# A change to a kernel

A Trainium2 kernel in raw Bass. Each change is traced through the code before it is run; then its result is given, and at the end why.

## The inputs

From the reference program:

~~~python
D_MODEL = 1024
BATCH = 1
SEQ = 512
DEPTH = 2
CHUNK = 64
N_META = 16
Q_BLOCK = 128
N_MIXERS = 3
NEG_INF = -1e30
REL_BUCKETS = 32
REL_MAX_DIST = 128
REL_HEADS = 16
D_FF = 2816
A_HEADS = 8
A_HD = 64
A_VD = 2 * A_HD
B_HEADS = 16
B_Q_RANK = 256
B_KV_RANK = 256
B_VD = 64
IDX_HEADS = 8
IDX_DIM = 64
TOPK_MAX = 256
C_Q_HEADS = 16
C_KV_HEADS = 2
C_GROUP = C_Q_HEADS // C_KV_HEADS
C_HD = 64
WINDOW = 128
WINDOW_CHUNKS = -(-WINDOW // CHUNK)
C_BEHIND = WINDOW_CHUNKS * CHUNK
DEPTH_2 = 1
HEAD_DIM = 64
ATTN_PATTERNS = ((128, 1), (512, 4), (2048, 16))
N_PATTERNS = 3
HEADS_PER_PATTERN = 4
N_ATTN_HEADS = N_PATTERNS * HEADS_PER_PATTERN
ATTN_WIDTH = N_ATTN_HEADS * HEAD_DIM
ATTN_OUT_WIDTH = HEADS_PER_PATTERN * HEAD_DIM
N_KEYS = ATTN_PATTERNS[0][0] // ATTN_PATTERNS[0][1] + 1
REL_MAX_DIST_2 = 2048
SSM_GROUP = 16
SSM_STATE = 64
SSM_WIDTH = 512
SSM_GROUPS = SSM_WIDTH // SSM_GROUP
DT_MIN = 1e-3
DT_MAX = 1e-1
MEM_LEN = 256
XATTN_HEADS = 4
XATTN_HEAD_DIM = 128
def setup_inputs(seed=0):
    out = dict(first_inputs(seed))
    for name, value in second_inputs(seed + 1).items():
        if name != "x":
            out[name + "_2"] = value
    return out
def setup_inputs(seed=0):
    import zlib
    import numpy as np
    out = dict(_drawn_inputs(seed))
    spreads = {}
    factors = {'a_lambda': 3.415,
     'b_q_norm': 8.0,
     'ffn1_norm_2': 8.0,
     'mix_norm_2': 8.0,
     'ssm_a_re_2': 64.0,
     'ssm_a_im_2': 35.472,
     'ssm_log_dt_2': 41.12,
     'ssm_b_re_2': 52.808,
     'ssm_b_im_2': 50.616,
     'ssm_c_re_2': 51.896,
     'ssm_c_im_2': 50.04,
     'mem_norm_2': 8.0,
     'ffn2_norm_2': 24.288,
     'final_norm_2': 7.944,
     'rel_table_2': 3.618}
    for name, (base, spread) in spreads.items():
        noise = np.random.default_rng([zlib.crc32(name.encode()), seed]).standard_normal(out[name].shape)
        drawn = base * np.exp(spread * noise) if base else spread * noise
        out[name] = __import__('jax').numpy.asarray(drawn.astype(out[name].dtype))
    for name, factor in factors.items():
        out[name] = (out[name] * factor).astype(out[name].dtype)
    return out
~~~

## The kernel

This version passes the check below. Parts that the changes do not touch are left out, as marked.

~~~python
import math
from contextlib import ExitStack
import numpy as np
import concourse.bass as bass
from concourse import mybir
F32 = mybir.dt.float32
F32R = mybir.dt.float32r
I32 = mybir.dt.int32
ALU = mybir.AluOpType
ACT = mybir.ActivationFunctionType
AX = mybir.AxisListType
P = 128
D = 1024
KC = D // P
META = 16
SEQ = 512
TOK = META + SEQ
# ... lines 18 to 20 left out
HEADS = 16
BUCKETS = 32
QT = SEQ // P
A_HEADS = 8
# ... lines 25 to 32 left out
STATE = 64
GROUPS = 32
SC = GROUPS * STATE // P
# ... lines 36 to 38 left out
BIAS_LEN = TOK + P - 1
# ... lines 40 to 45 left out
def build(nc, x_t, meta_t, mem_t, bias_onehot, dil_onehot, rel_bias, dil_table, gains, wi, wo, w_out,
# ... lines 47 to 49 left out
    with top:
        def sb(ctx, name, shape, dt=F32):
            return ctx.enter_context(nc.sbuf_tensor(name, shape, dt))
# ... lines 53 to 57 left out
                def _(pool):
                    for s in retired:
                        pool.sem_clear(s)
                    for s in got:
                        pool.sem_inc(s, 1)
# ... lines 63 to 65 left out
        acc = top.enter_context(nc.psum_tensor("acc", [P, 8, 512], F32))
        h = sb(top, "h", [P, KC, TOK])
        ident = sb(top, "ident", [P, P])
        ones = sb(top, "ones", [P, P])
        ones64 = sb(top, "ones64", [P, P])
        gain = sb(top, "gain", [P, 11, KC])
        eps_t = sb(top, "eps_t", [P, 1])
# ... lines 73 to 81 left out
            table = sb(st, "table", [BUCKETS, HEADS])
# ... lines 83 to 114 left out
                def _(pool):
                    pool.memset(ones[:, :], 1.0)
                    pool.memset(eps_t[:, :], EPS)
                    pool.memset(ident[:, :], 0.0).then_inc(zeroed, 1)
                    pool.wait_ge(zeroed, 2)
                    pool.affine_select(out=ident[:, :], in_=ident[:, :], compare_op=ALU.not_equal, fill=1.0,
                                       base=0, pattern=[[-1, P]], channel_multiplier=1)
# ... lines 122 to 144 left out
        def norm_stage(g, tag, src, at, n, dst, chunks=KC):
# ... lines 146 to 148 left out
                rstd = sb(st, tag + "rstd", [P, n])
# ... lines 150 to 164 left out
                    def _(pe):
                        for c in range(chunks):
                            pe.wait_ge(squared, 1 + c + 1)
                            for b, (a, w) in enumerate(pieces):
                                last = pe.matmul(acc[:, b, 0:w], ones[:, :], sq[:, c % 2, a:a + w],
                                                 start=c == 0, stop=c == chunks - 1)
                            last.then_inc(summed, 1)
                    @block.vector
                    def _(dve):
                        dve.wait_ge(rooted, 2)
                        dve.reciprocal(rstd[:, :], std[:, :])
                        dve.drain()
                        for c in range(chunks):
                            dve.scalar_tensor_tensor(dst[:, c, :], src[:, c, at:at + n], gain[:, g, c:c + 1],
                                                     rstd[:, :], ALU.mult, ALU.mult)
# ... lines 180 to 194 left out
                rstd = sb(st, tag + "rstd", [P, n])
# ... lines 196 to 418 left out
        def diff_stage():
            tiles = [META_TILE] + REAL_TILES
            NT = len(tiles)
# ... lines 422 to 550 left out
        def diff_heads(st, qk_all, v_all, bw, c_bw, nlam, o_nat, ssq, tiles, NT):
# ... lines 552 to 563 left out
            BANK = 512
# ... lines 565 to 646 left out
                    def squares(g, hd, s, t):
                        act.wait_ge(o_part, 1 + g + 1)
                        act.activation(junk[:, s, :], o_nat[:, t, bass.ds(P * hd, P)], ACT.Square,
                                       accum_out=ssq[:, bass.ds(g, 1)])
# ... lines 651 to 732 left out
                def _(act):
                    act.activation(std[:, :], ssq[:, :], ACT.Sqrt, scale=1.0 / P, bias=eps_t[:, :]
                                   ).then_inc(rooted, 1)
                    for hd in range(A_HEADS):
                        act.wait_ge(turned, 1 + hd + 1)
                        act.activation(o[:, hd, META:], acc[:, 2 * (hd % 2), :], ACT.Copy, scale=g_sub[:, :])
                        act.activation(o[:, hd, 0:META], acc[:, 2 * (hd % 2) + 1, 0:META], ACT.Copy,
                                       scale=g_sub[:, :]).then_inc(taken, 1)
# ... lines 741 to 788 left out
        def latents(st, xn, qn, ckv, ckv_t, g_lat, kidx, widx, qidx, bw, c_bw):
# ... lines 790 to 809 left out
            with nc.Block() as block:
                @block.sync
                def _(sp):
                    sp.dma_start(g_lat[:, :, :], b_gains).then_inc(landed, 16)
                    sp.dma_start(w[:, :, :], b_in.rearrange("c p n -> p c n")).then_inc(landed, 16)
                    sp.dma_start(w_i[:, :], b_idx).then_inc(landed, 16)
                    sp.dma_start(w_q[:, :], b_qidx).then_inc(landed, 16)
                    load_bias(sp, bw, c_bw)
# ... lines 818 to 863 left out
                def _(act):
                    for n, (c, bank, toks, rows) in enumerate(raw):
                        act.wait_ge(proj, 1 + n + 1)
                        cut = split_tokens(toks)
                        src = acc[0:rows, bank:bank + len(cut), 0:toks // len(cut)]
                        act.activation(folded(of(n, c, toks), toks), src, ACT.Copy)
                        act.activation(folded(sq[0:rows, n, 0:toks], toks), src, ACT.Square).then_inc(squared, 1)
                    for n, (bank, toks, rows, width) in enumerate(
# ... lines 872 to 874 left out
                        act.activation(folded(std[0:rows, n, 0:toks], toks),
                                       acc[0:rows, bank:bank + len(cut), 0:toks // len(cut)], ACT.Sqrt,
                                       scale=1.0 / width, bias=eps_t[0:rows, :]).then_inc(rooted, 1)
# ... lines 878 to 885 left out
                def _(dve):
# ... lines 887 to 891 left out
                    for n, (toks, rows) in enumerate(((SEQ, P), (TOK, P), (TOK, 64))):
# ... lines 893 to 895 left out
                        if n < 2:
                            to = (qn, ckv)[n]
# ... lines 898 to 925 left out
                def _(act):
                    for n, (i, hd) in enumerate(jobs):
                        keys = META + (i + 1) * P
                        act.wait_ge(scored, 1 + n + 1)
                        if n >= 2:
                            act.wait_ge(added, 1 + n - 1)
                        act.activation(act_r[:, n % 2, 0:keys], flat[:, 1024 * (n % 4):1024 * (n % 4) + keys],
                                       ACT.Relu, scale=64 ** -0.5).then_inc(relued, 1)
# ... lines 934 to 961 left out
        def latent_queries(st, qn, g_lat, q_all):
# ... lines 963 to 965 left out
            rstd = sb(st, "q_rstd", [P, 2, SEQ])
            w0, w1, proj, squared, summed, rooted, normed = sems(
                st, "q_w0 q_w1 q_proj q_squared q_summed q_rooted q_normed")
            landed = [w0, w1]
            with nc.Block() as block:
# ... lines 971 to 1008 left out
                def _(act):
                    def squares(i, u):
                        act.wait_ge(proj, 1 + 2 * i + u + 1)
                        act.activation(sq[:, u, :, :], acc[:, 2 * u:2 * u + 2, :], ACT.Square).then_inc(squared, 1)
                    def root(i, u, first=False):
# ... lines 1014 to 1016 left out
                        act.activation(std[:, u, :], acc[:, 4 + u, :], ACT.Sqrt, scale=1.0 / RANK,
                                       bias=eps_t[:, :]).then_inc(rooted, 1)
# ... lines 1019 to 1043 left out
        def latent_heads(st, q_all, ckv, ckv_t, mb, mix, bw, c_bw):
# ... lines 1045 to 1060 left out
            BANK = 512
            tiles = REAL_TILES
            NT = len(tiles)
            NH = B_HEADS // 2
            with nc.Block() as block:
                @block.sync
                def _(sp):
                    sp.dma_start(uv_all[:, :, :], b_uv.rearrange("h p n -> p h n")).then_inc(c_uv, 16)
# ... lines 1069 to 1084 left out
                def _(pe):
# ... lines 1086 to 1102 left out
                    def head(i, u, first=False, final=False):
                        hd = 2 * i + u
                        for t in range(NT):
# ... lines 1106 to 1113 left out
                            last.then_inc(turned, 1)
# ... lines 1115 to 1140 left out
                def _(act):
                    def exps(g, t):
                        keys = tiles[t][2]
                        act.wait_ge(logits, 1 + g + 1)
                        act.activation(e[:, t % 2, 0:keys], lg[:, t % 2, 0:keys], ACT.Exp,
                                       bias=nmx[:, t % 2:t % 2 + 1], accum_out=den[:, t % 2:t % 2 + 1]
                                       ).then_inc(expd, 1)
                    def store(g, i, u, t):
                        act.wait_ge(up_mm, 1 + g + 1)
                        act.activation(mix[64 * u:64 * u + 64, bass.ds(i, 1), t * P:(t + 1) * P].rearrange(
                            "p a c -> p (a c)"), acc[0:64, 2 + t % 2, 2 * P:3 * P], ACT.Copy).then_inc(up_ev, 1)
                    def head(i, u, first=False, final=False):
                        for t in range(NT):
                            g, keys = NT * (2 * i + u) + t, tiles[t][2]
                            full, rest = keys // P, keys % P
                            act.wait_ge(turned, 1 + g + 1)
# ... lines 1157 to 1160 left out
                            act.activation(pt[0:rest, t % 2, full, :], flat[0:rest, full * P:(full + 1) * P],
                                           ACT.Copy).then_inc(pt_ready, 1)
# ... lines 1163 to 1218 left out
                        head(i, 1)
                    head(NH - 1, 0)
                    head(NH - 1, 1, final=True)
                    take(NT * B_HEADS - 1, NT - 1)
        def mixer_stage():
            with ExitStack() as st:
                m = sb(st, "m_merged", [P, KC, SEQ])
# ... lines 1226 to 1237 stand in the diff
                        memory_stage(s2, xn, xa)
                    with ExitStack() as s2:
# ... lines 1240 to 1391 stand in the diff
                    pool.wait_ge(shape, 2)
                    pool.affine_select(out=groups[:, :], in_=groups[:, :], compare_op=ALU.is_ge, fill=0.0, base=0,
                                       pattern=[[-16, 8]], channel_multiplier=1).then_inc(shape, 1)
# ... lines 1395 to 1439 stand in the diff
                        dve.tensor_tensor(v[:, to, :], v[:, x, :], v[:, y, :], op)
                        dve.drain()
                    def ts(to, x, s1, op1, s2=None, op2=ALU.bypass):
                        if s2 is None:
                            dve.tensor_scalar(v[:, to, :], v[:, x, :], s1, None, op1)
                        else:
                            dve.tensor_scalar(v[:, to, :], v[:, x, :], s1, s2, op1, op2)
                        dve.drain()
                    def stt(to, x, s, y, op1, op2):
                        dve.scalar_tensor_tensor(v[:, to, :], v[:, x, :], s, v[:, y, :], op1, op2)
                        dve.drain()
                    def rounded(to, x, times):
                        ts(to, x, times, ALU.mult)
                        ts(to, to, ROUND, ALU.add)
                        ts(to, to, ROUND, ALU.subtract)
                    def exact_exp(to, x):
# ... lines 1456 to 1458 left out
                        stt(R, K, -0.693359375, T0, ALU.mult, ALU.add)
                        stt(R, K, 2.12194440e-4, R, ALU.mult, ALU.add)
                        ts(Q, R, 1.0 / math.factorial(10), ALU.mult)
                        for n in range(9, 0, -1):
                            stt(Q, Q, 1.0 / math.factorial(n), R, ALU.add, ALU.mult)
                        ts(K, K, 127.0, ALU.add, 8388608.0, ALU.mult)
                        dve.tensor_copy(ki[:, :], v[:, K, :])
                        dve.drain()
# ... lines 1467 to 1474 stand in the diff
                        last = dve.tensor_scalar(c_wide[:, :, :, n * 64:(n + 1) * 64].rearrange("p r c s -> p (r c) s"),
# ... lines 1476 to 1506 stand in the diff
                    dve.tensor_tensor(v[:, T1, :], v[:, NI, :], a[:, 1, :], ALU.mult)
                    dve.tensor_tensor(v[:, T2, :], v[:, NI, :], a[:, 0, :], ALU.mult)
                    dve.tensor_tensor(v[:, T3, :], v[:, NR, :], a[:, 1, :], ALU.mult)
                    dve.drain()
                    tt(C_RE, T0, T1, ALU.add)
                    tt(C_IM, T2, T3, ALU.subtract)
                    tt(C_RE, C_RE, DEN, ALU.mult)
                    tt(C_IM, C_IM, DEN, ALU.mult)
                    cr = v[:, C_RE, :].unsqueeze(2).to_broadcast([P, SC, 16])
                    ci = v[:, C_IM, :].unsqueeze(2).to_broadcast([P, SC, 16])
                    for r, op in ((0, ALU.subtract), (1, ALU.add)):
                        dve.tensor_tensor(bbar[:, r, :, :], b_in_[:, r, :, :], cr, ALU.mult)
                        dve.tensor_tensor(bpart[:, :, :], b_in_[:, 1 - r, :, :], ci, ALU.mult)
                        dve.drain()
                        dve.tensor_tensor(bbar[:, r, :, :], bbar[:, r, :, :], bpart[:, :, :], op)
# ... lines 1522 to 1537 stand in the diff
            bd = sb(st, "d_bd", [P, SLOTS, NEAR + 2 * P])
            q = sb(st, "d_q", [64, 3, SEQ])
            k_ = sb(st, "d_k", [64, 3, SEQ])
            v0 = sb(st, "d_v0", [P, 4, 64])
            v12 = sb(st, "d_v12", [P, 4, P])
            lg = sb(st, "d_lg", [P, 2, SEQ + 2 * P])
# ... lines 1544 to 1548 left out
            (c_bd, w0, w1, proj, q_ready, k_ready, v_ready, scored, logits, expd, weighed, turned, pt_ready,
             pv_mm, o_part) = sems(
# ... lines 1551 to 1554 left out
            BANK, WIDE = 512, SEQ + 2 * P
            with nc.Block() as block:
# ... lines 1557 to 1572 left out
                def _(pe):
                    def scores(hd, c):
                        cs = slice(c, SEQ, 4)
# ... lines 1576 to 1580 left out
                    with pe.Fori(0, SLOTS // 2) as i:
                        for s in range(2):
# ... lines 1583 to 1607 left out
                            for c in range(4):
# ... lines 1609 to 1616 left out
                                last.then_inc(turned, 1)
# ... lines 1618 to 1626 left out
                def _(act):
                    def exps(hd, c):
                        act.wait_ge(logits, 1 + 4 * hd + c + 1)
                        if c >= 2:
                            act.wait_ge(turned, 1 + 4 * hd + c - 1)
                        act.activation(e[:, c % 2, :], lg[:, c % 2, :], ACT.Exp, bias=nmx[:, c % 2:c % 2 + 1],
                                       accum_out=den[:, c % 2:c % 2 + 1]).then_inc(expd, 1)
                    with act.Fori(0, SLOTS) as hd:
# ... lines 1635 to 1640 left out
                        act.activation(v12[:, :, :].rearrange("p j c -> p (j c)"), acc[:, 4, :],
                                       ACT.Copy).then_inc(v_ready, 1)
                        exps(hd, 0)
                        for c in range(4):
                            if c < 3:
                                exps(hd, c + 1)
                            act.wait_ge(turned, 1 + 4 * hd + c + 1)
                            act.wait_ge(pv_mm, 1 + 4 * hd + c)
                            act.activation(pt[:, :, :].rearrange("p j c -> p (j c)"), flat[:, 0:WIDE],
                                           ACT.Copy).then_inc(pt_ready, 1)
# ... lines 1651 to 1691 left out
        def memory_stage(st, xn, xa):
# ... lines 1693 to 1703 left out
            (c_mem, landed, proj, ready, scored, maxed, expd, weighed, turned, pt_ready, pv_mm, o_part) = sems(
# ... lines 1705 to 1709 left out
                def _(sp):
                    sp.dma_start(mem[:, :, :], mem_t).then_inc(c_mem, 16)
                    sp.wait_ge(c_mem, 17)
# ... lines 1713 to 1715 left out
                def _(sp):
                    sp.dma_start(w[:, :, :].rearrange("p s n -> p (s n)"), x_qkv[0]).then_inc(landed, 16)
                    with sp.Fori(1, 4) as hd:
                        sp.wait_ge(proj, 1 + 3 * hd)
                        sp.dma_start(w[:, :, :].rearrange("p s n -> p (s n)"),
                                     x_qkv[bass.ds(hd, 1)].rearrange("a p n -> p (a n)")).then_inc(landed, 16)
# ... lines 1722 to 1805 left out
        def merge_stage(st, gates, yg, at_, xa, m):
# ... lines 1807 to 1811 left out
            part = sb(st, "g_part", [P, 3, SEQ])
            w0, w1, mm, gated, used, merged = sems(st, "g_w0 g_w1 g_mm g_gated g_used g_merged")
            landed = [w0, w1]
            GLU = 1
            with nc.Block() as block:
# ... lines 1817 to 1852 left out
                def _(dve):
                    dve.sem_inc(used, 3)
                    dve.sem_inc(merged, 1)
                    with dve.Fori(0, KC // 2) as i:
                        for b in range(2):
                            c = 2 * i + b
                            gate = gates[:, bass.ds(3 * c, 3), :]
# ... lines 1860 to 1888 left out
                def _(sp):
                    sp.dma_start(out, y[:, :, :]).then_inc(done, 16)
                    sp.wait_ge(done, 17)
                    sp.wait_ge(bias_there, 16)
                    sp.wait_ge(dil_there, 48)
# ... lines 1894 to 1910 left out
    bias = one_hot(two_sided_bucket(rel), np.ones(BIAS_LEN, bool), BUCKETS)
# ... lines 1912 to 1962 left out
    s_u = tiles(w2, [span(c * P, P) for c in range(4)])
    st = lambda v: v.reshape(SC, P).T
# ... lines 1965 to 1982 left out
    gate_w = tiles(w2, [span(g0 + s * D + c * P, P) for c in range(KC) for s in range(3)])
# ... lines 1984 to 2008 left out
~~~

## The check

Each version is built for the chip and then run in the instruction-level simulator with its race detector on. The run must end, and the outputs must be finite and agree with the reference within bounds. A version can fail by a data race, a semaphore race, a deadlock, NaN or inf, wrong values, a read of memory that it has not written, or a refusal by the build. The simulator fills memory that was never written with NaN and refuses most reads of bytes that still belong to an earlier tile.

## Change 1, to the kernel above

~~~diff
--- before.py
+++ after.py
@@ -1226,12 +1226,11 @@
                 with ExitStack() as s1:
                     xn = sb(s1, "m_xn", [P, KC, SEQ])
                     yg = sb(s1, "m_yg", [P, 4, SEQ])
+                    gates = sb(s1, "m_gates", [P, 3 * KC, SEQ])
+                    with ExitStack() as s2:
+                        scan_stage(s2, xn, yg, gates)
                     at_ = sb(s1, "m_at", [P, 2, SEQ])
                     xa = sb(s1, "m_xa", [P, 4, SEQ])
-                    gates = sb(s1, "m_gates", [P, 3 * KC, SEQ])
-                    norm_stage(7, "m_n_", h, META, SEQ, dst=xn)
-                    with ExitStack() as s2:
-                        scan_stage(s2, xn, yg, gates)
                     with ExitStack() as s2:
                         dilated_stage(s2, xn, at_)
                     with ExitStack() as s2:
@@ -1240,152 +1239,62 @@
                         merge_stage(s2, gates, yg, at_, xa, m)
                 project_stage(w_out[2], "m_p_", m, META, SEQ)
         def scan_stage(st, xn, yg, gates):
-            STEPS = (SEQ - 1).bit_length()
-            PAD = SEQ // 2
+            LEVELS = (SEQ - 1).bit_length()
+            FINE = 32
+            COARSE = SEQ // FINE
+            ROUND = 1.5 * 2 ** 23
+            (DT, X, K, R, Q, Z, MAG, ANG, SIN, HALF, COS, NR, NI, DEN, C_RE, C_IM, T0, T1, T2, T3) = range(20)
+            GATES = 3 * KC
+            GATE_BANK = (6, 7)
+            EARLY = 3
             u = sb(st, "s_u_t", [P, 4, SEQ])
             b_t = sb(st, "s_b_t", [P, 2, 4, P])
             c_t = sb(st, "s_c_t", [P, 2, SC, P])
-            pw = sb(st, "s_pw", [P, STEPS, 3, SC])
             d = sb(st, "s_dt", [P, 4])
-            with ExitStack() as s2:
-                scan_operands(s2, xn, u, b_t, c_t, pw, d, STEPS)
-            xa = sb(st, "s_xa", [P, 2, 2, PAD + SEQ])
-            xb = sb(st, "s_xb", [P, 2, 2, PAD + SEQ])
             gw = sb(st, "s_gw", [P, 3, KC * P])
-            bu_mm, bu_ready, scanned, y_mm, y_pre, gw0, gw1, gw2, gate_mm, gated = sems(
-                st, "s_bu_mm s_bu_ready s_scanned s_y_mm s_y_pre s_gw0 s_gw1 s_gw2 s_gate_mm s_gated")
-            gate_landed = [gw0, gw1, gw2]
-            GATE_BANK = (6, 7, 6)
-            with nc.Block() as block:
-                @block.sync
-                def _(sp):
-                    for k in range(3):
-                        sp.dma_start(gw[:, k, :], gate_w[k]).then_inc(gate_landed[k], 16)
-                    with sp.Fori(1, KC) as i:
-                        for k in range(3):
-                            sp.wait_ge(gate_mm, 1 + 3 * i + k - 2)
-                            sp.dma_start(gw[:, k, :], gate_w[bass.ds(3 * i + k, 1)].rearrange("a p n -> p (a n)")
-                                         ).then_inc(gate_landed[k], 16)
-                @block.tensor
-                def _(pe):
-                    def inputs(s):
-                        c, j = s // 4, s % 4
-                        js = slice(32 * j, 32 * j + 32)
-                        if s >= 2:
-                            pe.wait_ge(bu_ready, 1 + s - 1)
-                        for r in range(2):
-                            last = pe.matmul(acc[:, 2 * (s % 2) + r, :], b_t[js, r, c, :], u[js, c, :],
-                                             start=True, stop=True)
-                        last.then_inc(bu_mm, 1)
-                    def gate(n):
-                        k = n % 3
-                        pe.wait_ge(gate_landed[k], 1 + 16 * (n // 3 + 1))
-                        if n >= 3:
-                            pe.wait_ge(gated, 1 + n - (0, 2, 1)[k])
-                        elif n == 2:
-                            pe.wait_ge(gated, 2)
-                        for j in range(KC):
-                            last = pe.matmul(acc[:, GATE_BANK[k], :], gw[:, k, j * P:(j + 1) * P], xn[:, j, :],
-                                             start=j == 0, stop=j == KC - 1)
-                        last.then_inc(gate_mm, 1)
-                    inputs(0)
-                    inputs(1)
-                    for s in range(SC):
-                        for n in ((3 * s // 2,), (3 * (s // 2) + 1, 3 * (s // 2) + 2))[s % 2]:
-                            gate(n)
-                        pe.wait_ge(scanned, 1 + s + 2)
-                        if s % 4 == 0 and s >= 8:
-                            pe.wait_ge(y_pre, 1 + s // 4 - 1)
-                        for r in range(2):
-                            last = pe.matmul(acc[:, 4 + s // 4 % 2, :], c_t[:, r, s, :], xb[:, s % 2, r, PAD:],
-                                             start=s % 4 == 0 and r == 0, stop=s % 4 == 3 and r == 1)
-                        last.then_inc(y_mm, 1)
-                        if s + 2 < SC:
-                            inputs(s + 2)
-                @block.scalar
-                def _(act):
-                    def take_inputs(i, j, first=False):
-                        act.wait_ge(bu_mm, 1 + 2 * i + j + 1)
-                        if not first:
-                            act.wait_ge(scanned, 1 + 2 * i + j)
-                        act.activation(xa[:, j, :, PAD:], acc[:, 2 * j:2 * j + 2, :], ACT.Copy).then_inc(bu_ready, 1)
-                    def gate(i, k):
-                        act.wait_ge(gate_mm, 1 + 3 * i + k + 1)
-                        act.activation(gates[:, bass.ds(3 * i + k, 1), :].rearrange("p a c -> p (a c)"),
-                                       acc[:, GATE_BANK[k], :], ACT.Sigmoid).then_inc(gated, 1)
-                    take_inputs(0, 0, True)
-                    take_inputs(0, 1, True)
-                    with act.Fori(0, KC - 1) as i:
-                        gate(i, 0)
-                        take_inputs(i + 1, 0)
-                        gate(i, 1)
-                        gate(i, 2)
-                        take_inputs(i + 1, 1)
-                    for k in range(3):
-                        gate(KC - 1, k)
-                    for c in range(4):
-                        act.wait_ge(y_pre, 1 + c + 1)
-                        act.activation(yg[:, c, :], yg[:, c, :], ACT.Gelu_apprx_tanh)
-                @block.vector
-                def _(dve):
-                    dve.memset(xa[:, :, :, 0:PAD], 0.0)
-                    dve.memset(xb[:, :, :, 0:PAD], 0.0)
-                    dve.sem_inc(scanned, 1)
-                    dve.sem_inc(y_mm, 1)
-                    dve.drain()
-                    def chunk(c, bank):
-                        for j in range(4):
-                            s = 4 * c + j
-                            dve.wait_ge(bu_ready, 1 + s + 1)
-                            dve.wait_ge(y_mm, 1 + s)
-                            for k in range(STEPS):
-                                src, dst = (xa, xb)[k % 2], (xb, xa)[k % 2]
-                                back = PAD - (1 << k)
-                                pw_k = [pw[:, k, n, bass.ds(s, 1)] for n in range(3)]
-                                old = [src[:, j % 2, r, back:back + SEQ] for r in range(2)]
-                                now = [src[:, j % 2, r, PAD:] for r in range(2)]
-                                new = [dst[:, j % 2, r, PAD:] for r in range(2)]
-                                dve.scalar_tensor_tensor(new[0], old[1], pw_k[2], now[0], ALU.mult, ALU.add)
-                                dve.scalar_tensor_tensor(new[1], old[0], pw_k[1], now[1], ALU.mult, ALU.add)
-                                dve.drain()
-                                dve.scalar_tensor_tensor(new[0], old[0], pw_k[0], new[0], ALU.mult, ALU.add)
-                                last = dve.scalar_tensor_tensor(new[1], old[1], pw_k[0], new[1],
-                                                                ALU.mult, ALU.add)
-                                if k == STEPS - 1:
-                                    last.then_inc(scanned, 1)
-                                dve.drain()
-                        dve.wait_ge(y_mm, 1 + 4 * c + 5)
-                        cs = bass.ds(c, 1)
-                        dve.scalar_tensor_tensor(yg[:, cs, :].rearrange("p a c -> p (a c)"),
-                                                 u[:, cs, :].rearrange("p a c -> p (a c)"), d[:, cs],
-                                                 acc[:, bank, :], ALU.mult, ALU.add).then_inc(y_pre, 1)
-                    with dve.Fori(0, 2) as i:
-                        chunk(2 * i, 4)
-                        chunk(2 * i + 1, 5)
-        def scan_operands(st, xn, u, b_t, c_t, pw, d, STEPS):
             w = sb(st, "s_w", [P, 4, KC * P])
+            work = sb(st, "s_work", [P, 10, SEQ])
             a = sb(st, "s_a_in", [P, 3, SC])
             b_in_ = sb(st, "s_b_in", [P, 2, SC, 16])
             c_in_ = sb(st, "s_c_in", [P, 2, 4, STATE])
             bbar = sb(st, "s_bbar", [P, 2, SC, 16])
             bpart = sb(st, "s_bpart", [P, SC, 16])
             b_wide = sb(st, "s_b_wide", [P, 2, SC, 32])
-            c_wide = sb(st, "s_c_wide", [P, 2, 4, 512])
             groups = sb(st, "s_groups", [P, 8])
             v = sb(st, "s_v", [P, 20, SC])
             ki = sb(st, "s_ki", [P, SC], I32)
-            c_in, u_mm, b_wid, c_wid, turned, taken, ang, sins, shape = sems(
-                st, "s_c_load s_u_mm s_b_wid s_c_wid s_turned s_taken s_ang s_sins s_shape")
-            ROUND = 1.5 * 2 ** 23
-            (DT, X, K, R, Q, Z, MAG, ANG, SIN, HALF, COS, NR, NI, DEN, C_RE, C_IM, T0, T1, T2, T3) = range(20)
+            phase = sb(st, "s_phase", [P, LEVELS, 2, SC])
+            fine = sb(st, "s_fine", [P, 2, SC, FINE])
+            coarse = sb(st, "s_coarse", [P, 2, SC, COARSE])
+            spare = sb(st, "s_spare", [P, SEQ])
+            rstd = spare
+            nsq = work[:, 8:10, :]
+            c_wide = work[:, 0:8, :].rearrange("p (r c) s -> p r c s", r=2)
+            part = work[:, 0:4, :]
+            z = work[:, 4:6, :]
+            xs = work[:, 6:10, :].rearrange("p (j r) t -> p j r t", j=2)
+            turns = w[:, 0:3, :].rearrange("p k (r t) -> p k r t", r=2)
+            (c_in, u_there, gw0, gw1, gw2, sq_a, sq_d, summed, rooted, normed, u_mm, u_ready, b_wid, c_wid, b_turned,
+             c_turned, b_taken, c_taken, ang, sins, shape, phased, spun, rotated, bu_mm, bu_free, scanned, y_mm, y_pre,
+             gate_mm, gated, steady) = sems(
+                st, " ".join("s_" + s for s in
+                             "c_in u_there gw0 gw1 gw2 sq_a sq_d summed rooted normed u_mm u_ready b_wid c_wid b_turned "
+                             "c_turned b_taken c_taken ang sins shape phased spun rotated bu_mm bu_free scanned y_mm "
+                             "y_pre gate_mm gated steady".split()))
+            gate_there = [gw0, gw1, gw2]
+            at_step = [[n for n in range(EARLY, GATES) if (n - EARLY) * SC // (GATES - EARLY) == s] for s in range(SC)]
             with nc.Block() as block:
                 @block.sync
                 def _(sp):
+                    sp.dma_start(w[:, :, :], s_u.rearrange("c p n -> p c n")).then_inc(u_there, 16)
                     sp.dma_start(a[:, :, :], s_a).then_inc(c_in, 16)
                     sp.dma_start(b_in_[:, :, :, :], s_b).then_inc(c_in, 16)
                     sp.dma_start(c_in_[:, :, :, :], s_c).then_inc(c_in, 16)
                     sp.dma_start(d[:, :], s_d).then_inc(c_in, 16)
-                    sp.dma_start(w[:, :, :], s_u.rearrange("c p n -> p c n")).then_inc(c_in, 16)
+                    for n in range(GATES):
+                        if n >= 3:
+                            sp.wait_ge(gate_mm, 1 + n - 2)
+                        sp.dma_start(gw[:, n % 3, :], gate_w[n]).then_inc(gate_there[n % 3], 16)
                 @block.gpsimd
                 def _(pool):
                     pool.memset(groups[:, :], 1.0).then_inc(shape, 1)
@@ -1395,45 +1304,143 @@
                     pool.wait_ge(shape, 3)
                     pool.affine_select(out=groups[:, :], in_=groups[:, :], compare_op=ALU.is_ge, fill=0.0, base=15,
                                        pattern=[[16, 8]], channel_multiplier=-1).then_inc(shape, 1)
+                    for table in (fine, coarse):
+                        pool.memset(table[:, 0, :, 0:1], 1.0)
+                        pool.memset(table[:, 1, :, 0:1], 0.0)
+                    pool.drain()
+                    def double(table, k, n):
+                        def by(r):
+                            return phase[:, k, r, :].unsqueeze(2).to_broadcast([P, SC, n])
+                        t = spare[:, 0:SC * n].rearrange("p (s n) -> p s n", s=SC)
+                        for r, x, y, op in ((0, 0, 1, ALU.subtract), (1, 1, 0, ALU.add)):
+                            pool.tensor_tensor(table[:, r, :, n:2 * n], table[:, 0, :, 0:n], by(x), ALU.mult)
+                            pool.tensor_tensor(t, table[:, 1, :, 0:n], by(y), ALU.mult)
+                            pool.drain()
+                            pool.tensor_tensor(table[:, r, :, n:2 * n], table[:, r, :, n:2 * n], t, op)
+                            pool.drain()
+                    pool.wait_ge(phased, 2)
+                    for k in range(LEVELS):
+                        if 1 << k < FINE:
+                            double(fine, k, 1 << k)
+                        else:
+                            double(coarse, k, (1 << k) // FINE)
+                    pool.wait_ge(u_mm, 5)
+                    t = spare[:, :].rearrange("p (a b) -> p a b", a=COARSE)
+                    for s in range(SC):
+                        if s >= 3:
+                            pool.wait_ge(rotated, 1 + s - 2)
+                        def slow(r):
+                            return coarse[:, r, s, :].unsqueeze(2).to_broadcast([P, COARSE, FINE])
+                        def fast(r):
+                            return fine[:, r, s, :].unsqueeze(1).to_broadcast([P, COARSE, FINE])
+                        for r, x, y, op in ((0, 0, 1, ALU.subtract), (1, 1, 0, ALU.add)):
+                            to = turns[:, s % 3, r, :].rearrange("p (a b) -> p a b", a=COARSE)
+                            pool.tensor_tensor(to, slow(0), fast(x), ALU.mult)
+                            pool.tensor_tensor(t, slow(1), fast(y), ALU.mult)
+                            pool.drain()
+                            last = pool.tensor_tensor(to, to, t, op)
+                            if r == 0:
+                                pool.drain()
+                        last.then_inc(spun, 1)
+                        pool.drain()
                 @block.tensor
                 def _(pe):
-                    pe.wait_ge(c_in, 81)
+                    for c in range(KC):
+                        pe.wait_ge((sq_a, sq_d)[c % 2], 1 + c // 2 + 1)
+                        last = pe.matmul(acc[:, 4, :], ones[:, :], nsq[:, c % 2, :], start=c == 0, stop=c == KC - 1)
+                        last.then_inc(summed, 1)
+                    pe.wait_ge(u_there, 17)
                     for c in range(4):
                         for k in range(KC):
+                            if c == 0:
+                                pe.wait_ge(normed, 1 + k + 1)
                             last = pe.matmul(acc[:, c, :], w[:, c, k * P:(k + 1) * P], xn[:, k, :],
                                              start=k == 0, stop=k == KC - 1)
                         last.then_inc(u_mm, 1)
+                    def gate(n):
+                        pe.wait_ge(gate_there[n % 3], 1 + 16 * (n // 3 + 1))
+                        if n >= 2:
+                            pe.wait_ge(gated, 1 + n - 1)
+                        for k in range(KC):
+                            last = pe.matmul(acc[:, GATE_BANK[n % 2], :], gw[:, n % 3, k * P:(k + 1) * P], xn[:, k, :],
+                                             start=k == 0, stop=k == KC - 1)
+                        last.then_inc(gate_mm, 1)
+                    for n in range(EARLY):
+                        gate(n)
                     pe.wait_ge(b_wid, 2)
+                    pe.wait_ge(rooted, 2)
                     for r in range(2):
                         for c in range(4):
                             last = pe.transpose(acc[:, 4 + r, c * P:(c + 1) * P],
                                                 b_wide[:, r, 4 * c:4 * c + 4, :].rearrange("p s c -> p (s c)"),
                                                 ident[:, :])
-                    last.then_inc(turned, 1)
+                    last.then_inc(b_turned, 1)
                     pe.wait_ge(c_wid, 2)
-                    for r in range(2):
-                        for c in range(4):
-                            n = 4 * r + c
-                            if n >= 2:
-                                pe.wait_ge(taken, 1 + n - 1)
-                            for j in range(4):
-                                last = pe.transpose(acc[:, 6 + n % 2, j * P:(j + 1) * P],
-                                                    c_wide[:, r, c, j * P:(j + 1) * P], ident[:, :])
-                            last.then_inc(turned, 1)
+                    pe.wait_ge(u_ready, 5)
+                    for n in range(8):
+                        if n >= 2:
+                            pe.wait_ge(c_taken, 1 + n - 1)
+                        for j in range(4):
+                            last = pe.transpose(acc[:, 2 + n % 2, j * P:(j + 1) * P],
+                                                c_wide[:, n // 4, n % 4, j * P:(j + 1) * P], ident[:, :])
+                        last.then_inc(c_turned, 1)
+                    def inputs(s):
+                        c, j = s // 4, s % 4
+                        js = slice(32 * j, 32 * j + 32)
+                        if s >= 2:
+                            pe.wait_ge(bu_free, 1 + s - 1)
+                        for r in range(2):
+                            last = pe.matmul(acc[:, 2 * (s % 2) + r, :], b_t[js, r, c, :], u[js, c, :],
+                                             start=True, stop=True)
+                        last.then_inc(bu_mm, 1)
+                    pe.wait_ge(b_taken, 2)
+                    inputs(0)
+                    pe.wait_ge(c_taken, 9)
+                    inputs(1)
+                    for s in range(SC):
+                        for n in at_step[s]:
+                            gate(n)
+                        pe.wait_ge(scanned, 1 + s + 1)
+                        if s % 4 == 0 and s >= 8:
+                            pe.wait_ge(y_pre, 1 + s // 4 - 1)
+                        for r in range(2):
+                            last = pe.matmul(acc[:, 4 + s // 4 % 2, :], c_t[:, r, s, :], xs[:, s % 2, r, :],
+                                             start=s % 4 == 0 and r == 0, stop=s % 4 == 3 and r == 1)
+                        last.then_inc(y_mm, 1)
+                        if s + 2 < SC:
+                            inputs(s + 2)
                 @block.scalar
                 def _(act):
+                    for c in range(0, KC, 2):
+                        if c >= 2:
+                            act.wait_ge(summed, 1 + c - 1)
+                        act.activation(nsq[:, 0, :], h[:, c, META:], ACT.Square).then_inc(sq_a, 1)
+                    act.wait_ge(summed, 1 + KC)
+                    act.activation(rstd[:, :], acc[:, 4, :], ACT.Sqrt, scale=1.0 / D, bias=eps_t[:, :]
+                                   ).then_inc(rooted, 1)
                     for c in range(4):
                         act.wait_ge(u_mm, 1 + c + 1)
-                        act.activation(u[:, c, :], acc[:, c, :], ACT.Copy)
+                        act.activation(u[:, c, :], acc[:, c, :], ACT.Copy).then_inc(u_ready, 1)
                     act.wait_ge(ang, 2)
                     act.activation(v[:, SIN, :], v[:, ANG, :], ACT.Sin)
                     act.activation(v[:, HALF, :], v[:, ANG, :], ACT.Sin, scale=0.5).then_inc(sins, 1)
-                    act.wait_ge(turned, 2)
-                    act.activation(b_t[:, :, :, :].rearrange("p r c s -> p r (c s)"), acc[:, 4:6, :], ACT.Copy)
+                    def gate(n):
+                        act.wait_ge(gate_mm, 1 + n + 1)
+                        act.activation(gates[:, n, :], acc[:, GATE_BANK[n % 2], :], ACT.Sigmoid).then_inc(gated, 1)
+                    for n in range(EARLY):
+                        gate(n)
+                    act.wait_ge(b_turned, 2)
+                    act.activation(b_t[:, :, :, :].rearrange("p r c s -> p r (c s)"), acc[:, 4:6, :],
+                                   ACT.Copy).then_inc(b_taken, 1)
                     for n in range(8):
-                        act.wait_ge(turned, 1 + n + 2)
+                        act.wait_ge(c_turned, 1 + n + 1)
                         act.activation(c_t[:, n // 4, 4 * (n % 4):4 * (n % 4) + 4, :].rearrange("p j c -> p (j c)"),
-                                       acc[:, 6 + n % 2, :], ACT.Copy).then_inc(taken, 1)
+                                       acc[:, 2 + n % 2, :], ACT.Copy).then_inc(c_taken, 1)
+                    for n in range(EARLY, GATES):
+                        gate(n)
+                    for c in range(4):
+                        act.wait_ge(y_pre, 1 + c + 1)
+                        act.activation(yg[:, c, :], yg[:, c, :], ACT.Gelu_apprx_tanh)
                 @block.vector
                 def _(dve):
                     def tt(to, x, y, op):
@@ -1467,8 +1474,32 @@
                         dve.scalar_tensor_tensor(v[:, to, :], v[:, Q, :], 1.0, ki[:, :].bitcast(F32),
                                                  ALU.add, ALU.mult)
                         dve.drain()
-                    dve.wait_ge(c_in, 81)
+                    for c in range(1, KC, 2):
+                        if c >= 3:
+                            dve.wait_ge(summed, 1 + c - 1)
+                        dve.tensor_tensor(nsq[:, 1, :], h[:, c, META:], h[:, c, META:], ALU.mult).then_inc(sq_d, 1)
+                    dve.wait_ge(rooted, 2)
+                    dve.reciprocal(rstd[:, :], rstd[:, :])
+                    dve.drain()
+                    for c in range(KC):
+                        dve.scalar_tensor_tensor(xn[:, c, :], h[:, c, META:], gain[:, 7, c:c + 1], rstd[:, :],
+                                                 ALU.mult, ALU.mult).then_inc(normed, 1)
+                    dve.wait_ge(c_in, 65)
                     dve.wait_ge(shape, 4)
+                    dve.tensor_copy(v[:, X, :], a[:, 2, :])
+                    dve.memset(b_wide[:, :, :, :], 0.0)
+                    dve.drain()
+                    exact_exp(DT, X)
+                    dve.tensor_tensor(v[:, Z, :], a[:, 0, :], v[:, DT, :], ALU.mult)
+                    dve.tensor_tensor(v[:, ANG, :], a[:, 1, :], v[:, DT, :], ALU.mult)
+                    dve.drain()
+                    rounded(K, ANG, 1.0 / (2 * math.pi))
+                    stt(ANG, K, -6.28125, ANG, ALU.mult, ALU.add)
+                    stt(ANG, K, -1.9350051879882812e-3, ANG, ALU.mult, ALU.add)
+                    stt(ANG, K, -(2 * math.pi - 6.28125 - 1.9350051879882812e-3), ANG, ALU.mult, ALU.add)
+                    dve.tensor_scalar(v[:, ANG, :], v[:, ANG, :], 3.1415925, -3.1415925, ALU.min,
+                                      ALU.max).then_inc(ang, 1)
+                    exact_exp(MAG, Z)
                     dve.tensor_scalar(c_in_[:, 1, :, :], c_in_[:, 1, :, :], -1.0, None, ALU.mult)
                     dve.drain()
                     for n in range(8):
@@ -1476,31 +1507,40 @@
                                                  c_in_[:, :, :, :].rearrange("p r c s -> p (r c) s"),
                                                  groups[:, n:n + 1], None, ALU.mult)
                     last.then_inc(c_wid, 1)
-                    dve.memset(b_wide[:, :, :, :], 0.0)
-                    dve.tensor_copy(v[:, X, :], a[:, 2, :])
-                    dve.drain()
-                    exact_exp(DT, X)
-                    dve.tensor_tensor(v[:, Z, :], a[:, 0, :], v[:, DT, :], ALU.mult)
-                    dve.tensor_tensor(v[:, ANG, :], a[:, 1, :], v[:, DT, :], ALU.mult)
-                    dve.drain()
-                    exact_exp(MAG, Z)
-                    rounded(K, ANG, 1.0 / (2 * math.pi))
-                    stt(ANG, K, -6.28125, ANG, ALU.mult, ALU.add)
-                    stt(ANG, K, -1.9350051879882812e-3, ANG, ALU.mult, ALU.add)
-                    stt(ANG, K, -(2 * math.pi - 6.28125 - 1.9350051879882812e-3), ANG, ALU.mult, ALU.add)
-                    dve.tensor_scalar(v[:, ANG, :], v[:, ANG, :], 3.1415925, -3.1415925, ALU.min,
-                                      ALU.max).then_inc(ang, 1)
                     dve.wait_ge(sins, 2)
                     tt(COS, HALF, HALF, ALU.mult)
                     ts(COS, COS, -2.0, ALU.mult, 1.0, ALU.add)
-                    dve.tensor_tensor(pw[:, 0, 0, :], v[:, MAG, :], v[:, COS, :], ALU.mult)
-                    dve.tensor_tensor(pw[:, 0, 1, :], v[:, MAG, :], v[:, SIN, :], ALU.mult)
+                    def unit(k):
+                        dve.tensor_tensor(v[:, T2, :], v[:, T0, :], v[:, T1, :], ALU.add)
+                        dve.drain()
+                        ts(T2, T2, -0.5, ALU.mult, 1.5, ALU.add)
+                        for r in range(2):
+                            dve.tensor_tensor(phase[:, k, r, :], phase[:, k, r, :], v[:, T2, :], ALU.mult)
+                        dve.drain()
+                    def squares(k):
+                        dve.tensor_tensor(v[:, T0, :], phase[:, k, 0, :], phase[:, k, 0, :], ALU.mult)
+                        dve.tensor_tensor(v[:, T1, :], phase[:, k, 1, :], phase[:, k, 1, :], ALU.mult)
+                        dve.drain()
+                    dve.tensor_copy(phase[:, 0, 0, :], v[:, COS, :])
+                    dve.tensor_copy(phase[:, 0, 1, :], v[:, SIN, :])
                     dve.drain()
-                    dve.tensor_scalar(v[:, NR, :], pw[:, 0, 0, :], 1.0, None, ALU.subtract)
-                    dve.tensor_copy(v[:, NI, :], pw[:, 0, 1, :])
+                    squares(0)
+                    unit(0)
+                    for k in range(LEVELS - 1):
+                        squares(k)
+                        dve.tensor_tensor(phase[:, k + 1, 0, :], v[:, T0, :], v[:, T1, :], ALU.subtract)
+                        dve.scalar_tensor_tensor(phase[:, k + 1, 1, :], phase[:, k, 0, :], 2.0, phase[:, k, 1, :],
+                                                 ALU.mult, ALU.mult)
+                        dve.drain()
+                        squares(k + 1)
+                        unit(k + 1)
+                    dve.sem_inc(phased, 1)
+                    dve.tensor_tensor(v[:, NR, :], v[:, MAG, :], v[:, COS, :], ALU.mult)
+                    dve.tensor_tensor(v[:, NI, :], v[:, MAG, :], v[:, SIN, :], ALU.mult)
                     dve.tensor_tensor(v[:, T0, :], a[:, 0, :], a[:, 0, :], ALU.mult)
                     dve.tensor_tensor(v[:, T1, :], a[:, 1, :], a[:, 1, :], ALU.mult)
                     dve.drain()
+                    ts(NR, NR, 1.0, ALU.subtract)
                     tt(DEN, T0, T1, ALU.add)
                     dve.reciprocal(v[:, DEN, :], v[:, DEN, :])
                     dve.tensor_tensor(v[:, T0, :], v[:, NR, :], a[:, 0, :], ALU.mult)
@@ -1522,16 +1562,43 @@
                         dve.drain()
                     dve.tensor_copy(b_wide[0:64, :, :, 0:16], bbar[0:64, :, :, :])
                     dve.tensor_copy(b_wide[64:P, :, :, 16:32], bbar[64:P, :, :, :]).then_inc(b_wid, 1)
-                    for k in range(STEPS):
-                        dve.tensor_scalar(pw[:, k, 2, :], pw[:, k, 1, :], -1.0, None, ALU.mult)
-                        if k < STEPS - 1:
-                            dve.tensor_tensor(v[:, T0, :], pw[:, k, 0, :], pw[:, k, 0, :], ALU.mult)
-                            dve.tensor_tensor(v[:, T1, :], pw[:, k, 1, :], pw[:, k, 1, :], ALU.mult)
-                            dve.tensor_tensor(v[:, T2, :], pw[:, k, 0, :], pw[:, k, 1, :], ALU.mult)
+                    dve.wait_ge(c_taken, 9)
+                    for s in range(SC):
+                        j = s % 2
+                        cos, sin = turns[:, s % 3, 0, :], turns[:, s % 3, 1, :]
+                        b_re, b_im = acc[:, 2 * j, :], acc[:, 2 * j + 1, :]
+                        dve.wait_ge(bu_mm, 1 + s + 1)
+                        dve.wait_ge(spun, 1 + s + 1)
+                        dve.tensor_tensor(part[:, 0, :], b_re, cos, ALU.mult)
+                        dve.tensor_tensor(part[:, 1, :], b_im, sin, ALU.mult)
+                        dve.tensor_tensor(part[:, 2, :], b_im, cos, ALU.mult)
+                        dve.tensor_tensor(part[:, 3, :], b_re, sin, ALU.mult).then_inc(bu_free, 1)
+                        dve.tensor_tensor(z[:, 0, :], part[:, 0, :], part[:, 1, :], ALU.add)
+                        dve.drain()
+                        dve.tensor_tensor(z[:, 1, :], part[:, 2, :], part[:, 3, :], ALU.subtract)
+                        dve.drain()
+                        for r in range(2):
+                            dve.tensor_tensor_scan(z[:, r, :], v[:, MAG, s:s + 1].to_broadcast([P, SEQ]), z[:, r, :],
+                                                   0.0, ALU.mult, ALU.add)
                             dve.drain()
-                            dve.tensor_tensor(pw[:, k + 1, 0, :], v[:, T0, :], v[:, T1, :], ALU.subtract)
-                            dve.tensor_scalar(pw[:, k + 1, 1, :], v[:, T2, :], 2.0, None, ALU.mult)
-                            dve.drain()
+                        if s >= 2:
+                            dve.wait_ge(y_mm, 1 + s - 1)
+                        dve.tensor_tensor(part[:, 0, :], z[:, 0, :], cos, ALU.mult)
+                        dve.tensor_tensor(part[:, 1, :], z[:, 1, :], sin, ALU.mult)
+                        dve.tensor_tensor(part[:, 2, :], z[:, 0, :], sin, ALU.mult)
+                        dve.tensor_tensor(part[:, 3, :], z[:, 1, :], cos, ALU.mult).then_inc(rotated, 1)
+                        dve.drain()
+                        dve.tensor_tensor(xs[:, j, 0, :], part[:, 0, :], part[:, 1, :], ALU.subtract)
+                        dve.tensor_tensor(xs[:, j, 1, :], part[:, 2, :], part[:, 3, :], ALU.add).then_inc(scanned, 1)
+                        dve.drain()
+                        if s % 4 == 1 and s > 4:
+                            finish = s // 4 - 1
+                            dve.wait_ge(y_mm, 1 + 4 * finish + 4)
+                            dve.scalar_tensor_tensor(yg[:, finish, :], u[:, finish, :], d[:, finish:finish + 1],
+                                                     acc[:, 4 + finish % 2, :], ALU.mult, ALU.add).then_inc(y_pre, 1)
+                    dve.wait_ge(y_mm, 1 + SC)
+                    dve.scalar_tensor_tensor(yg[:, 3, :], u[:, 3, :], d[:, 3:4], acc[:, 5, :], ALU.mult,
+                                             ALU.add).then_inc(y_pre, 1)
         def dilated_stage(st, xn, at_):
             QKW, NEAR = KC * 384, SEQ + 3
             w = sb(st, "d_w", [P, 2, QKW + KC * 192])
~~~

### Trace

**Step 1. Hunks in order.**
- `mixer_stage`: `norm_stage(7, ...)` is removed; `gates` is allocated before `scan_stage`, `at_` and `xa` after it.
- `scan_stage`: `scan_operands`, `pw`, `xa`/`xb` go. `work` [P,10,SEQ], `phase`, `fine`, `coarse`, `spare` and many semaphores come. Aliases: `rstd`=spare, `nsq`=work 8:10, `c_wide`=work 0:8, `part`=work 0:4, `z`=work 4:6, `xs`=work 6:10, `turns`=w 0:3.
- sync: loads, plus 24 gate loads through 3 slots of `gw`.
- gpsimd: tables by doubling, then `turns` per s.
- tensor: norm sum in bank 4, u in banks 0-3, gates in 6/7, b transposes in 4/5, c transposes in 2/3, inputs in 0-3, y in 4/5.
- scalar: squares, root, u, sines, gates, copies, Gelu.
- vector: squares, norm, operands, phases, then rotate, scan, rotate back for 16 steps.

**Step 2. Space.** Top: h 16896, three [P,P] tiles 1536, gain 352, eps 4. m 16384, xn 16384, yg 8192, gates 49152: 108900 so far. u 8192, b_t 4096, c_t 16384, d 16, gw 12288, w 16384, work 20480: 186740. a 192, b_in 2048, c_in_ 2048, bbar 2048, bpart 1024, b_wide 4096, groups 32, v 1280, ki 64, phase 1152, fine 4096, coarse 2048, spare 2048: 208916. The usable size is about 208 KiB, leaving about 3,900 bytes. The top-level allocations in the left-out lines are not visible; the printed ones fit.

**Step 3. Norm now inside the block.** Square c=0 goes to slot 0 by ScalarE, c=1 to slot 1 by VectorE. For c=2, `act.wait_ge(summed, 1 + c - 1)` is 2, so matmul 0 has read slot 0. For c=7, VectorE waits for 7, i.e. six matmuls, and matmul 5 has read slot 1. The root waits for 9, all eight. Then `rooted` 2, reciprocal, drain, eight `xn` writes with `normed`; u chunk c=0 waits for `normed` 2 to 9. The later gates follow all eight. Who writes `xn` before its first read is thus settled.

**Step 4. Aliases.** Does the pool overwrite `spare` while it serves as `rstd`? `pool.wait_ge(phased, 2)` follows VectorE's xn writes and many drains. `turns` over `w`: `pool.wait_ge(u_mm, 5)` follows all four u groups, which had waited for the load. `part`, `z`, `xs` over `c_wide`: `dve.wait_ge(c_taken, 9)` comes after all transposes. `c_wide` does not overlap `nsq`.

**Step 5. Tables.** LEVELS is 9. k=0..4 double `fine` from 1 to 32; k=5..8 double `coarse` from 1 to 16. The scratch needs at most 16*16=256 of 512 elements. Each product pair is drained before its sum. With t=32a+b the table is exp(i·t·theta). Broadcast operands are on free dimensions, fp32 in SBUF, within the reach of GpSimd. For slot reuse, s=3 waits for `rotated` 2, which is s=0 rotated back; s=15 waits for 14, s=12 done.

**Step 6. Mathematics.** Input times exp(-i·theta·t): real `part0+part1`, imaginary `part2-part3`. The scan multiplies the state by MAG and adds z. Rotation back is `part0-part1` and `part2+part3`. This is the same recurrence as the old one. `unit` applies one Newton step of the norm and is drained on both sides.

**Step 7. Gates and PSUM banks.** Load n waits for `gate_mm` n-1, so gate n-3 has read the slot; n=3 waits for 2. Gate n waits for `gated` n, so gate n-2 has left bank 6 or 7. Bank 4: `rooted` 2 precedes the b transposes. Banks 2/3: `u_ready` 5 precedes the c transposes. Banks 0/1 are free after u; inputs(1) waits for `c_taken` 9. inputs(2) waits for `bu_free` 2, inputs(15) for 15. y in banks 4/5: s=8 waits for `y_pre` 2 (written at VectorE step 5), s=12 for 3 (written at step 9). The last chunk is read from bank 5, which is 4+3%2.

**Step 8. Deadlock.** ScalarE waits for `ang` before the early gates, while gate(2) on TensorE waits for gate 0. VectorE reaches `ang` with only `rooted`, `c_in` 65 and `shape` 4, all independent of the gates. VectorE's step-5 finish waits for `y_mm` 5, TensorE step 3, already released by `scanned`. There is no cycle.

**Step 9. VectorE loop, first half, s=0.** Four multiplications write `part[:, 0..3, :]`; the fourth carries `.then_inc(bu_free, 1)`. The next instruction is `dve.tensor_tensor(z[:, 0, :], part[:, 0, :], part[:, 1, :], ALU.add)`. Is anything between the writes of part 0 and 1 and this read? No wait and no `dve.drain()`; the first drain stands after the read. `bu_free` is waited on only by TensorE. The drain that follows does cover `part[2]` and `part[3]` for `z[:, 1, :]`, but comes too late for `z[:, 0, :]`.

**Step 10. Could queue order suffice?** The Trainium skill (VectorE, the DRAIN section) says the pipeline flush does not make a same-engine read-after-write safe, and that a semaphore or an intervening op removed the stale read in measurement. Here part 1 has two ops between its write and its read, and part 0 three, so silicon may well give right values. That is a measurement of staleness, not an ordering edge, and a race detector looks for the edge. In this same loop the second half has `dve.drain()` between its four products and `xs[:, j, 0, :]`; the T0 to T3 products are likewise drained before `tt(C_RE, T0, T1, ...)`. Nothing printed orders this pair.

**Step 11. The rest of the loop.** Scan r=0 reads z 0 after a drain, and z 1 is drained too. `xs` reuse: s=2 waits for `y_mm` 2, step 0 read. The next trip's overwrite of part 0 follows drains. No second unordered pair appears.

**Step 12. Weighing.** Space is tight but adds up on the printed lines; values, counts and banks hold. The unordered write and read of `part[:, 0:2, :]` occurs at s=0 on every schedule and repeats 16 times. The forecast is that the race detector stops there with a data race. The remaining doubt is whether it accepts intervening ops as order.

Verdict before the run: it fails with a data race (chance of passing: 8 in 100).

### Result

The version failed with a data race.

~~~text
RaceCondition: Single-core race (core 0)
READ(s_work) without proper synchronization with prior op WRITE(s_work) which is DVE instruction #1830, but this READ is only synchronized with DVE instructions through #1829.
Prior Instruction I-11584 : DVE TensorTensor wait:S[s_spun]>=2 out=[dt.float32@s_work_set:[[5120, 128], [1, 512]]] in=[dt.float32@acc_set:[[4096, 128], [1, 512]], dt.float32@s_w_set:[[4096, 128], [1, 512]]] op=AluOpType.mult 
Current Instruction I-11588 : DVE TensorTensor out=[dt.float32@s_work_set+2048:[[5120, 128], [1, 512]]] in=[dt.float32@s_work_set:[[5120, 128], [1, 512]], dt.float32@s_work_set+512:[[5120, 128], [1, 512]]] op=AluOpType.add 
~~~

## Trying a fix

Step 9 found this fault. I-11584, VectorE instruction #1830, is the s=0 product into `part[:, 0, :]`, at the start of `s_work`. I-11588 is the sum into `z[:, 0, :]`, offset 2048, and it is synchronized only through #1829. A drain between products and sum is needed.

~~~diff
--- before.py
+++ after.py
@@ -1574,6 +1574,6 @@
                         dve.tensor_tensor(part[:, 2, :], b_im, cos, ALU.mult)
                         dve.tensor_tensor(part[:, 3, :], b_re, sin, ALU.mult).then_inc(bu_free, 1)
+                        dve.drain()
                         dve.tensor_tensor(z[:, 0, :], part[:, 0, :], part[:, 1, :], ALU.add)
-                        dve.drain()
                         dve.tensor_tensor(z[:, 1, :], part[:, 2, :], part[:, 3, :], ALU.subtract)
                         dve.drain()
~~~

The moved drain orders all four products before both sums, and the drain after `z[:, 1, :]` still orders both sums before the scans. Counts, space and values stay as they were. The remaining risk is a second fault later in the loop or in left-out lines, which the first stop hid, such as the overwrite of `part` or of `turns`; the printed waits and drains cover those. Chance of passing: 85 in 100.

The patched version passed the check.

The pass confirms that the moved `dve.drain()` orders the products before both sums. It does not confirm behaviour on a chip, where the patched version was not run. The patch cures the fault, adds no drain and gives up nothing of the change. The two sums lose the drain between them, but write disjoint `z` slots. The printed lines show no other place to mend.

## Why change 1 failed

The deciding rule is that the race detector wants a drain or an awaited semaphore between a VectorE write and a later VectorE read of the same bytes. The message and the passing run bear out the need for order and the drain as one way to give it; no run here tried a semaphore in its place. Before the change, the scan loop kept it: `dve.drain()` stood between the two writes of `new` and their reads. The Trainium skill (VectorE, the DRAIN section) measured that one intervening op removes the stale read, so a chip would probably read right values, though that is no guarantee.

The trace in hindsight. The forecast before the first run was right, and by the true cause. Step 9 decided it, and step 12's claim that the fault is met at s=0 holds. The result settles the doubt left in steps 10 and 12 for part 0: three intervening ops do not count as order for the checker. Recounted, step 2's 208916 bytes and about 3,900 spare hold, as do the slot and semaphore values of steps 3, 5, 7 and 8. The word "only" in step 8 is false: before `ang`, VectorE also waits for `summed` 3, 5 and 7. TensorE's norm matmuls release those waits before any gate, so the finding of no cycle stands. Step 2 rested partly on top-level allocations in left-out lines; the patched version, with the same allocations, passed, so the space suffices. That pass also bears out step 11, which found no second unordered pair.

To carry over. When a VectorE loop is rewritten with several products followed by their sums, check that a drain or an awaited semaphore stands before the first sum, not only before the second; intervening ops on the queue do not satisfy the race detector.
